# Two-block hybrid transformer forward pass with dense and routed feed-forward layers

A Trainium2 kernel in raw Bass, and a series of changes to it. Each change is traced through the code, then its result is given.

The kernel keeps the residual `xT` in SBUF and runs two stages of layers over it: a printed Python loop unrolls the first, and a `Loop` runs `layer2` for the second. Weight units stream through `raw`, are split by ScalarE and VectorE into `whi` and `wlo`, and for a split unit `mm3` sums three matmuls to regain precision. Each of `pe`, `act` and `dve` is a lane with one semaphore: `did` counts a step, `after` waits for a step of any lane, and `next`, on a `Serial` lane, also waits for the lane's own latest step. PSUM banks are handed over by `claim`, which makes TensorE wait for the step that `empty` recorded. After a `Loop` the counts are advanced by the fixed steps per pass, such as `LAYER_STEPS`.

## The inputs

The reference program's inputs, by name, type and shape:

~~~text
x: float32 [1, 256, 1024]
norm_mix: float32 [2, 1024]
w_in: float32 [2, 1024, 3336]
attn_f_bias: float32 [2, 8]
q_norm_gain: float32 [2, 64]
k_norm_gain: float32 [2, 64]
conv_w: float32 [2, 3, 256]
hgrn_lb_logits: float32 [2, 256]
mix_out_gain: float32 [2, 1024]
w_out: float32 [2, 1024, 1024]
norm_ffn: float32 [2, 1024]
ffn_w_gate: float32 [1, 1024, 3584]
ffn_w_up: float32 [1, 1024, 3584]
ffn_w_down: float32 [1, 3584, 1024]
moe_router_w: float32 [1, 1024, 8]
moe_router_b: float32 [1, 8]
moe_w_gate: float32 [1, 8, 1024, 3584]
moe_w_up: float32 [1, 8, 1024, 3584]
moe_w_down: float32 [1, 8, 3584, 1024]
ln1_g_2: float32 [2, 1024]
w_in_2: float32 [2, 1024, 6048]
a_q_norm_2: float32 [2, 64]
a_k_norm_2: float32 [2, 64]
b_lambda_2: float32 [2, 4, 32]
b_subln_2: float32 [2, 64]
c_q_norm_2: float32 [2, 384]
c_kv_norm_2: float32 [2, 256]
c_w_uq_2: float32 [2, 384, 768]
c_w_ukv_2: float32 [2, 256, 1024]
w_branch_2: float32 [2, 3, 512, 1024]
w_out_2: float32 [2, 1024, 1024]
ln2_g_2: float32 [2, 1024]
w_ff1_2: float32 [2, 1024, 4096]
w_ff2_2: float32 [2, 4096, 1024]
final_g_2: float32 [1024]
~~~

## The kernel

This version passes the check below. Parts that the changes do not touch are left out, as marked.

~~~python
from contextlib import ExitStack
import numpy as np
import concourse.bass as bass
from concourse import mybir
F32 = mybir.dt.float32
F32R = mybir.dt.float32r
ACT = mybir.ActivationFunctionType
ALU = mybir.AluOpType
AX = mybir.AxisListType.X
P = 128
S = 256
NT = S // P
D = 1024
DK = D // P
DEPTH = 2
HD = 64
NH = 8
SLOT = [0, 2, 1, 3]
UNIT = 2048
UC = UNIT // DK
RAW, SPLIT = 3, 3
LEAD = 2
EPS = 1e-6
TINY = 1e-30
LN_CUT = 2.0 ** -60
NEG = -1e30
D_FF = 3584
G1 = D_FF // UC
NE = 8
D_FF2 = 4096
G2 = D_FF2 // UC
LEVELS = 8
U_BLK1 = 2 + 2 + 2 + 3 + 4 + 4
U_FFN = 3 * G1
U_BLK2 = 2 + 1 + 6 + 3 + 2 + 1 + 12 + 6 + 4 + 2 * G2
EXPERT_STEPS = (11, 17, 21)
LAYER_STEPS = (59, 130, 170)
V1 = dict(norm_mix=(0, 8), norm_ffn=(8, 16), mix_gain=(16, 24), qg=(24, 25), kg=(25, 26),
          conv=(26, 32), fbias=(32, 40), wf=(40, 104))
V1N = 104
V2 = dict(ln1=(0, 8), ln2=(8, 16), aq=(16, 17), ak=(17, 18), bsub=(18, 19), cq=(19, 22),
          ckv=(22, 24), lam=(24, 152), lam_init=(152, 153))
V2N = 153
LAMBDA_INIT = [0.8 - 0.6 * float(np.exp(-0.3 * l)) for l in range(DEPTH)]
class Step:
    def __init__(self, sem, value):
        self.sem, self.value = sem, value
class Lane:
    def __init__(self, engine, sem):
        self.engine, self.sem = engine, sem
        self.base, self.count = 0, 0
    def after(self, *steps):
        for step in steps:
            if step is not None:
                self.engine.wait_ge(step.sem, step.value)
    def now(self):
        return Step(self.sem, self.base + self.count)
    def when(self, *steps):
        self.after(*steps)
        return self.engine
    def did(self, instruction):
        instruction.then_inc(self.sem, 1)
        self.count += 1
        return self.now()
class Serial(Lane):
    def next(self, *steps):
        if not (isinstance(self.base, int) and self.base + self.count == 0):
            self.after(self.now())
        self.after(*steps)
        return self.engine
def build(nc, io):
    ctx = ExitStack()
    with ctx:
        def sem(name):
            return ctx.enter_context(nc.semaphore(name))
# ... lines 76 to 82 left out
        def at(name, shape, offset, dtype=F32):
            return nc.alloc_sbuf_tensor_at(name, shape, dtype, offset=offset)
        def rows(shape):
            n = 4
            for x in shape[1:]:
                n *= x
            return (n + 31) // 32 * 32
        def put(name, shape, dtype=F32):
            nonlocal top
            t = at(name, shape, top, dtype)
            top += rows(shape)
            return t
        raw = [put(f"raw{i}", [P, UNIT]) for i in range(RAW)]
        whi = [put(f"whi{i}", [P, UNIT], F32R) for i in range(SPLIT)]
        wlo = [put(f"wlo{i}", [P, UNIT], F32R) for i in range(SPLIT)]
        xT = put("xT", [P, DK, S])
        slow_raw = at("slow_raw", [P, UNIT], top)
        hT = put("hT", [P, DK, S])
        at_hhi, at_hlo = top, top + rows([P, DK, S])
        hhi = put("hhi", [P, DK, S], F32R)
        hlo = put("hlo", [P, DK, S], F32R)
        v1 = put("v1", [P, DEPTH, V1N])
        v2 = put("v2", [P, DEPTH, V2N])
        vx = put("vx", [P, 8 + 64 + 8 + 64])
        selT = put("selT", [16, DK, P])
        ident = put("ident", [P, P])
        ones = put("ones", [P, P])
        zero = put("zero", [P, 512])
        epsc = put("epsc", [P, 1])
        rs = put("rs", [16, S])
        small = put("small", [P, 512])
        rstd = small[:, 0:S]
        selw = put("selw", [P, DK, 16])
        stat = put("stat", [P, 4, 8])
        at_overflow = put("overflow", [1, 1], mybir.dt.int32)
        at_pms = put("pms", [P, S], F32R)
        iota = put("iota", [P, P])
        arena = top
        class Region:
            def __init__(self, start):
                self.top = start
            def put(self, name, shape, dtype=F32):
                t = at(name, shape, self.top, dtype)
                self.top += rows(shape)
                return t
        PS = ctx.enter_context(nc.psum_tensor("PS", [P, 8, 512], F32))
        emptied = [None] * 8
        def banks(b, n):
            return PS[:, b:b + n, :].rearrange("p b c -> p (b c)")
        def claim(b, n=1):
            for step in {id(s): s for s in emptied[b:b + n] if s is not None}.values():
                pe.after(step)
        def empty(b, n, step):
            for i in range(b, b + n):
                emptied[i] = step
            return step
        class Stream:
            def __init__(self, raw, lead, raw_landed, used, first_unit=0, used0=0):
                self.raw, self.lead, self.raw_landed, self.used = raw, lead, raw_landed, used
                self.first_unit, self.used0 = first_unit, used0
                self.base = self.n = self.k0 = self.rounds = 0
# ... lines 144 to 148 left out
            def at(self):
                return self.base + self.n
            def taken(self):
                return Step(self.used, self.at() + self.used0)
        class Split(Stream):
            def prepare(self, u, k):
# ... lines 155 to 158 left out
                landed, count = self.load(u, k)
                nc.scalar.wait_ge(landed, count)
                if not first:
                    nc.scalar.wait_ge(unit_used, u - SPLIT + 1)
                nc.scalar.activation(whi[s][:], self.raw[k % RAW][:], ACT.Copy).then_inc(hi_ready, 1)
                nc.vector.wait_ge(hi_ready, u + 1)
                nc.vector.tensor_tensor(wlo[s][:], self.raw[k % RAW][:], whi[s][:].bitcast(F32),
                                        ALU.subtract).then_inc(lo_ready, 1)
            def take(self):
                self.prepare(self.at() + LEAD, self.k0 + self.n + LEAD)
                nc.tensor.wait_ge(lo_ready, self.at() + 1)
                self.n += 1
                s = (self.k0 + self.n - 1) % SPLIT
                return whi[s], wlo[s]
        class Whole(Stream):
            def take(self):
                nc.sync.wait_ge(self.used, self.at() + self.used0)
                landed, count = self.load(self.at(), self.k0 + self.n)
                nc.tensor.wait_ge(landed, count)
                self.n += 1
                return self.raw[0], None
        stream = main = Split(raw, LEAD, raw_landed, unit_used)
        def take():
            return stream.take()
        def release(mm):
            mm.then_inc(stream.used, 1)
            return stream.taken()
        class Loop:
            def __init__(self, n, steps, units):
                self.n, self.steps, self.units = n, steps, units
# ... lines 189 to 201 left out
            def __exit__(self, *a):
# ... lines 203 to 206 left out
                for x, (b, c), k in zip((pe, act, dve), self.old, self.steps):
                    x.base, x.count = b, c + self.n * k
                stream.base, stream.n, stream.k0, stream.rounds = self.at
                stream.n += self.n * self.units
        n_loaded = 0
        def fetch(dst, src):
            nonlocal n_loaded
            nc.sync.dma_start(dst, src).then_inc(loaded, 16)
            n_loaded += 1
        def fetched():
            return Step(loaded, 16 * n_loaded)
        x_loaded = sem("x_loaded")
        nc.sync.dma_start(xT[:], io["xT"]).then_inc(x_loaded, 16)
        nc.sync.dma_start(v1[:], io["v1"]).then_inc(x_loaded, 16)
        dve.did(dve.next().memset(ones[:], 1.0))
        dve.did(dve.next().memset(zero[:], 0.0))
        dve.did(dve.next().memset(epsc[:], EPS))
        act.after(dve.now())
        pe.after(dve.now())
        for u in range(LEAD):
            main.prepare(u, u)
        fetch(v2[:], io["v2"])
        fetch(vx[:], io["vx"])
        fetch(selT[:], io["selT"])
        fetch(ident[:], io["ident"])
        fetch(selw[:], io["selw"])
        fetch(iota[:], io["iota"])
        for lane in (pe, act, dve):
            lane.after(Step(x_loaded, 32))
        def mm3(out, a_hi, a_lo, b_hi, b_lo, start, stop):
            if b_lo is None:
                nc.tensor.matmul(out, a_hi.bitcast(F32), b_hi, start=start, stop=False, skip_group_check=True)
                return nc.tensor.matmul(out, a_lo.bitcast(F32), b_hi, start=False, stop=stop,
                                        skip_group_check=True)
            nc.tensor.matmul(out, a_hi, b_hi, start=start, stop=False, skip_group_check=True)
            nc.tensor.matmul(out, a_hi, b_lo, start=False, stop=False, skip_group_check=True)
            return nc.tensor.matmul(out, a_lo, b_hi, start=False, stop=stop, skip_group_check=True)
        def split(hi, lo, src, *after):
            act.did(act.next(*after).activation(hi, src, ACT.Copy))
            return dve.did(dve.next(act.now(), *after).tensor_tensor(lo, src, hi.bitcast(F32), ALU.subtract))
        h_ready = [None] * (DK // 2)
        x_added = [None] * (DK // 2)
        def unit_T(bank, hi, lo, nk=DK, cols=UC, width=P, *after):
            w_hi, w_lo = take()
            claim(bank)
            pe.after(*after)
            wh = w_hi[:, 0:nk * cols].rearrange("p (k c) -> p k c", k=nk)
            wl = w_lo[:, 0:nk * cols].rearrange("p (k c) -> p k c", k=nk)
            for f in range(2):
                for k in range(nk):
                    if hi is hhi and k % 2 == 0 and h_ready[k // 2]:
                        pe.after(h_ready[k // 2])
                        h_ready[k // 2] = None
                    mm = mm3(PS[0:width, bank, f * S:(f + 1) * S], wh[:, k, f * width:(f + 1) * width],
                             wl[:, k, f * width:(f + 1) * width], hi[:, k, :], lo[:, k, :],
                             k == 0, k == nk - 1)
            return release(mm)
        def unit_tok(bank, hi, lo, *after):
            w_hi, w_lo = take()
            claim(bank)
            pe.after(*after)
            wh = w_hi[:].rearrange("p (k c) -> p k c", k=DK)
            wl = w_lo[:].rearrange("p (k c) -> p k c", k=DK)
            for t in range(NT):
                for k in range(DK):
                    ts = slice(t * P, (t + 1) * P)
                    mm = mm3(PS[:, bank, t * UC:(t + 1) * UC], hi[:, k, ts], lo[:, k, ts],
                             wh[:, k, :], wl[:, k, :], k == 0, k == DK - 1)
            return release(mm)
        fillers = []
        def fill(n=1):
            for _ in range(min(n, len(fillers))):
                fillers.pop(0)()
        SUMS = 6
        def group_rstd(src, nt, sel_of, rows_, scale, sq, *after):
            act.did(act.next(*after).activation(sq, src, ACT.Square))
            squared = act.now()
            fill()
            claim(SUMS)
            pe.after(squared)
            for t in range(nt):
                mm = nc.tensor.matmul(PS[0:rows_, SUMS, 0:S], sel_of(t), sq[:, t, :],
                                      start=t == 0, stop=t == nt - 1)
            pe.did(mm)
            act.did(act.next(pe.now(), dve.now()).activation(rs[0:rows_, :], PS[0:rows_, SUMS, 0:S], ACT.Sqrt,
                                                  bias=epsc[0:rows_, :], scale=scale))
            empty(SUMS, 1, act.now())
            dve.did(dve.next(act.now()).reciprocal(rs[0:rows_, :], rs[0:rows_, :]))
            spread_ready = dve.now()
            fill()
            pe.after(spread_ready)
        def apply_rstd(dst, src, nt, selT_of, rows_, gain, banks4):
            for t0 in range(0, nt, 2):
                b = banks4[(t0 // 2) % len(banks4)]
                n = min(2, nt - t0)
                claim(b)
                for t in range(t0, t0 + n):
                    mm = nc.tensor.matmul(PS[:, b, (t - t0) * S:(t - t0 + 1) * S], selT_of(t), rs[0:rows_, :],
                                          start=True, stop=True)
                pe.did(mm)
                for t in range(t0, t0 + n):
                    dve.did(dve.when(pe.now()).scalar_tensor_tensor(
                        out=dst[:, t, :], in0=src[:, t, :], scalar=gain(t),
                        in1=PS[:, b, (t - t0) * S:(t - t0 + 1) * S], op0=ALU.mult, op1=ALU.mult))
                empty(b, 1, dve.now())
            return dve.now()
        def whole_norm(gain, split_it=True):
            claim(SUMS)
            n = DK // 2
            for j in range(n):
                act.did(act.when(x_added[j]).activation(hT[:, 2 * j:2 * j + 2, :], xT[:, 2 * j:2 * j + 2, :],
                                                        ACT.Square))
                pe.after(act.now())
                for t in (2 * j, 2 * j + 1):
                    mm = nc.tensor.matmul(PS[:, SUMS, 0:S], ones[:], hT[:, t, :], start=t == 0, stop=t == DK - 1)
            pe.did(mm)
            act.did(act.next(pe.now(), dve.now()).activation(rstd, PS[:, SUMS, 0:S], ACT.Sqrt,
                                                             bias=epsc[:], scale=1.0 / D))
            empty(SUMS, 1, act.now())
            dve.did(dve.next(act.now()).reciprocal(rstd, rstd))
            dve.after(dve.now())
            halved = []
            for j in range(n + 1):
                if j < n:
                    for t in (2 * j, 2 * j + 1):
                        ins = nc.vector.scalar_tensor_tensor(out=hT[:, t, :], in0=xT[:, t, :], scalar=gain(t),
                                                             in1=rstd, op0=ALU.mult, op1=ALU.mult)
                    dve.did(ins)
                    if split_it:
                        act.did(act.when(dve.now()).activation(hhi[:, 2 * j:2 * j + 2, :],
                                                               hT[:, 2 * j:2 * j + 2, :], ACT.Copy))
                        halved.append(act.now())
                if j and split_it:
                    ts = slice(2 * j - 2, 2 * j)
                    h_ready[j - 1] = dve.did(dve.when(halved[j - 1]).tensor_tensor(
                        hlo[:, ts, :], hT[:, ts, :], hhi[:, ts, :].bitcast(F32), ALU.subtract))
            x_added[:] = [None] * n
        def norm_to_h(gain):
            whole_norm(gain)
        def pe_idle():
            return None if isinstance(stream.at(), int) and stream.at() == 0 else stream.taken()
        def settle():
            steps = [x.now() for x in (pe, act, dve)] + [pe_idle()]
            for lane in (pe, act, dve):
                lane.after(*steps)
            for b in range(8):
                emptied[b] = None
            h_ready[:] = x_added[:] = [None] * (DK // 2)
        def add_to_x(tile0, bank, step):
            out = xT[:, tile0:tile0 + 2, :].rearrange("p t s -> p (t s)")
            x_added[tile0 // 2] = dve.did(dve.next(step).tensor_tensor(out, out, PS[:, bank, :], ALU.add))
            return empty(bank, 1, dve.now())
        def project_to_x(hi, lo, ready):
            for j in range(DK // 2):
                step = unit_T(j, hi, lo, DK, UC, P, ready)
                add_to_x(2 * j, j, step)
        class Job:
            def __init__(self, pair, keys=S, bias=None, less=None, value=None, place=None, dst=None,
                         decay=None):
                self.pair = pair
                self.keys = keys
                self.decay = decay
                self.bias = bias
                self.less = less
                self.value = value
                self.place = place
                self.dst = dst
        PB = 4
        def attention(jobs, pbs, pts, stat):
            N = len(jobs)
            turned, ready, scored, copied, used, buf, ptb = ([None] * N for _ in range(7))
            turns = [0]
            def score(n):
                j, b, pb, w = jobs[n], 2 * (n % 2), pbs[n % PB], jobs[n].keys
                sp = PS[:, b:b + 2, :].rearrange("p b (h k) -> p b h k", h=2)
                m, z = stat[:, n % PB, 0:4], stat[:, n % PB, 4:8]
                free = turned[n - PB + (jobs[n - PB].value is None)] if n >= PB else None
                claim(b, 2)
                for i in range(4):
                    q, k = j.pair(i)
                    out = sp[:, i // 2, i % 2, 0:w]
                    mm = nc.tensor.matmul(out, q, k, start=True, stop=j.decay is None)
                    if j.decay:
                        mm = nc.tensor.matmul(out, *j.decay(i), start=False, stop=True)
                pe.did(mm)
                dve.after(pe.now(), free)
# ... lines 393 to 498 left out
        E = rh.put("E", [P, 2, LEVELS, P])
# ... lines 500 to 502 left out
        rkt = rh.put("rkt", [P, NT, S])
        lf = rh.put("lf", [P, NT, S])
        lf2 = rh.put("lf2", [P, NT, S])
        aT = rh.put("aT", [P, NT, 512])
        cy = rh.put("cy", [P, 2, S])
        aX = hT[:, 2:4, :].rearrange("p t s -> p (t s)")
        am = hT[:, 0:2, :].rearrange("p t s -> p (t s)")
        ry = Region(rw.top)
        yhi = ry.put("yhi", [P, DK, S], F32R)
# ... lines 512 to 514 left out
        ahi = [rf.put(f"ahi{i}", [P, 2, S], F32R) for i in range(2)]
        alo = [rf.put(f"alo{i}", [P, 2, S], F32R) for i in range(2)]
        fin = ra.top, rh.top, ry.top
        assert max(fin) <= nc.sbuf_usable_end, (fin, nc.sbuf_usable_end)
        for name in ("tri", "cmask", "bsum", "lmask", "onehot"):
            fetch(dict(tri=tri, cmask=cmask, bsum=bsum, lmask=lmask, onehot=onehot)[name][:], io[name])
        fetch(lbw[:], io["lbw"])
        def lower_bounds():
            a, b = lbw[:, 0, :], lbw[:, 1, :]
            m, t = pb1[0][:, 0, :], pb1[0][:, 1, :]
            v = lambda out, x, y, op: dve.did(dve.next().tensor_tensor(out, x, y, op))
            v(m, a, b, ALU.max)
            v(a, a, m, ALU.subtract)
            v(b, b, m, ALU.subtract)
            act.did(act.next(dve.now()).activation(lbw[:], lbw[:], ACT.Exp))
            dve.after(act.now())
            v(t, a, b, ALU.add)
            dve.did(dve.next().reciprocal(t, t))
            v(a, a, t, ALU.mult)
            v(b, b, t, ALU.mult)
            v(lbl[:, 0, :], a, a, ALU.subtract)
            v(t, a, b, ALU.add)
            v(lbl[:, 1, :], t, a, ALU.subtract)
            dve.did(dve.next().tensor_scalar(lbw[:], lbl[:], -1.0, 1.0, ALU.mult, ALU.add))
        def vec1(l, name):
            a, b = V1[name]
            return v1[:, l, a:b]
        def head_norm(buf, nt, gain, sq, *after):
            group_rstd(buf, nt, lambda t: selw[:, t, :], 16, 1.0 / HD, sq, *after)
            return apply_rstd(buf, buf, nt, lambda t: selT[:, t, :], 16, gain, [4, 5])
        def evacuate(dst, bank, step, scale=1.0, func=ACT.Copy, *after):
            act.did(act.when(step, *after).activation(dst, PS[:, bank, :], func, scale=scale))
            return empty(bank, 1, act.now())
        def pair(t, i):
            return t[:, 2 * i:2 * i + 2, :].rearrange("p t s -> p (t s)")
        def forget_decay(l):
            wf = vec1(l, "wf").rearrange("p (k h) -> p k h", k=DK)
            claim(6)
            pe.after(dve.now())
            for t in range(NT):
# ... lines 555 to 583 left out
        def flat(t):
            return t[:].rearrange("p t s -> p (t s)")
        def by_unit(unit, dst, scale=1.0, func=ACT.Copy):
            def run():
                step = unit(7, hhi, hlo)
                act.did(act.when(step).activation(dst, PS[:, 7, :], func, scale=scale))
                empty(7, 1, act.now())
            fillers.append(run)
        def forgetting_attention(l):
            for i in range(4):
                evacuate(pair(qkT, i), 4 + i % 2, unit_T(4 + i % 2, hhi, hlo))
            projected = act.now()
            for i in range(2):
                b = 4 + i
                step = unit_tok(b, hhi, hlo)
                act.did(act.when(step).activation(
                    vtok[:, :, i * UC:(i + 1) * UC], PS[:, b, :].rearrange("p (t c) -> p t c", t=NT), ACT.Copy))
                empty(b, 1, act.now())
            for dst in (cx, cb, cc1):
                by_unit(unit_T, flat(dst))
            by_unit(unit_T, flat(rq), func=ACT.Silu)
            by_unit(unit_tok, flat(zf))
            by_unit(unit_tok, flat(ri))
            by_unit(unit_T, flat(rgs), func=ACT.Silu)
            qs = small[:, 500:501]
            dve.did(dve.next().tensor_scalar(qs, vec1(l, "qg"), HD ** -0.5, None, ALU.mult))
            dve.after(dve.now(), act.now())
            if l == 0:
                for lane in (pe, act, dve):
                    lane.after(fetched())
                lower_bounds()
            forget_decay(l)
            head_norm(qkT[:], 8, lambda t: qs if t < 4 else vec1(l, "kg"), hT[:], dve.now(), pe.now())
            pe.after(dve.now(), act.now())
            jobs = []
            for t in range(NT):
                for c in range(2):
                    def head(i, c=c):
                        return 4 * c + SLOT[i]
                    def operands(i, t=t, head=head):
                        h = head(i)
                        lo = HD * (h % 2)
                        return (qkT[lo:lo + HD, h // 2, t * P:(t + 1) * P],
                                qkT[lo:lo + HD, 4 + h // 2, 0:(t + 1) * P])
                    jobs.append(Job(
                        operands, keys=(t + 1) * P,
                        decay=lambda i, t=t, head=head: (onehot[:, head(i), :], nd[:, 0:(t + 1) * P]),
                        bias=lambda i, t=t, head=head: (dq[:, t, head(i):head(i) + 1], cmask[:, t, 0:(t + 1) * P]),
                        value=lambda i, b, head=head: vtok[:, b, head(i) * HD:(head(i) + 1) * HD],
                        place=lambda i: (HD * (SLOT[i] % 2), SLOT[i] // 2),
                        dst=yT[:, 2 * c:2 * c + 2, t * P:(t + 1) * P]))
            attention(jobs, pb1, pt1, stat)
            fill(len(fillers))
        def short_conv(l):
            w = vec1(l, "conv").rearrange("p (t j) -> p t j", t=2)
            dve.did(dve.next(act.now()).memset(cu[:, :, 0:2], 0.0))
            dve.did(dve.next().tensor_tensor(cu[:, :, 2:2 + S], cc1[:], cx[:], ALU.mult))
            for t in range(2):
                dve.did(dve.next().tensor_scalar(cy[:, t, :], cu[:, t, 0:S], w[:, t, 0:1], None, ALU.mult))
                for j in (1, 2):
                    dve.did(dve.next().scalar_tensor_tensor(
                        out=cy[:, t, :], in0=cu[:, t, j:j + S], scalar=w[:, t, j:j + 1],
                        in1=cy[:, t, :], op0=ALU.mult, op1=ALU.add))
            dve.did(dve.next().tensor_tensor(pair(yT, 2), flat(cb), flat(cy), ALU.mult))
        def hgrn(l):
            act.after(dve.now())
            act.did(act.next().activation(flat(lf), flat(zf), ACT.Sigmoid))
            act.did(act.next().activation(flat(rkt), flat(zf), ACT.Sigmoid, scale=-1.0))
            lb = lbl[:, l, :].unsqueeze(1).to_broadcast([P, NT, S])
            om = lbw[:, l, :].unsqueeze(1).to_broadcast([P, NT, S])
            dve.did(dve.next(act.now()).tensor_tensor(lf[:], lf[:], om, ALU.mult))
            dve.did(dve.next().tensor_tensor(lf[:], lf[:], lb, ALU.add))
            dve.did(dve.next().tensor_tensor(rkt[:], rkt[:], om, ALU.mult))
            dve.did(dve.next().tensor_scalar(lf2[:], lf[:], TINY, 1.0 / LN_CUT, ALU.max, ALU.mult))
            dve.did(dve.next().tensor_scalar(lf2[:], lf2[:], 1.0, None, ALU.min))
            dve.did(dve.next().tensor_scalar(lf[:], lf[:], LN_CUT, None, ALU.max))
            act.did(act.next(dve.now()).activation(lf[:], lf[:], ACT.Ln))
            act.did(act.next().activation(lf2[:], lf2[:], ACT.Ln))
            dve.did(dve.next(act.now()).tensor_tensor(lf[:], lf[:], lf2[:], ALU.add))
            claim(6)
            pe.after(dve.now())
            kp = PS[:, 6, :].rearrange("p (g s) -> p g s", g=2)
            for g in range(2):
                for t in range(NT):
                    mm = nc.tensor.transpose(kp[:, g, t * P:(t + 1) * P], rkt[:, t, g * P:(g + 1) * P], ident[:])
            pe.did(mm)
            act.did(act.next(pe.now()).activation(flat(rk), PS[:, 6, :], ACT.Copy))
            empty(6, 1, act.now())
            for t in range(NT):
                claim(0, 4)
                pe.after(dve.now())
                for g in range(2):
                    for c in range(2):
                        mm = nc.tensor.matmul(PS[:, 2 * g + c, :], lf[:, t, g * P:(g + 1) * P],
                                              bsum[:, t, c * 512:(c + 1) * 512], start=True, stop=True)
                pe.did(mm)
                act.did(act.next(pe.now(), dve.now()).activation(
                    E[:].rearrange("p g l s -> p (g l s)"), banks(0, 4), ACT.Exp))
                empty(0, 4, act.now())
                for g in range(2):
                    over = lambda x: x[:, g, t * P:(t + 1) * P].unsqueeze(1).to_broadcast([P, LEVELS, P])
                    dve.did(dve.next(act.now(), pe.now()).tensor_tensor(qe[:, g, :, :], E[:, g, :, :], over(rq), ALU.mult))
                    dve.did(dve.next().tensor_tensor(ke[:, t, g, :, :], E[:, g, :, :], over(rk), ALU.mult))
                ready = dve.now()
                for v in range(LEVELS):
                    b = v % 2 * 2
                    claim(b, 2)
                    pe.after(ready)
                    for h in range(4):
                        lo, g = HD * (h % 2), h // 2
                        ks = ke[lo:lo + HD, t, g, v, :] if v < LEVELS - 1 else rk[lo:lo + HD, g, t * P:(t + 1) * P]
                        qs = qe[lo:lo + HD, g, v, :] if v < LEVELS - 1 else rq[lo:lo + HD, g, t * P:(t + 1) * P]
                        mm = nc.tensor.matmul(PS[:, b + h % 2, g * P:(g + 1) * P], ks, qs, start=True, stop=True)
                    pe.did(mm)
                    mask = lmask[:, v, :].unsqueeze(1).unsqueeze(1).to_broadcast([P, 2, 2, P])
                    dst = aT[:, t, :] if v == 0 else am
                    dve.did(dve.next(pe.now()).tensor_tensor(
                        dst.rearrange("p (b g s) -> p b g s", b=2, g=2),
                        PS[:, b:b + 2, 0:2 * P].rearrange("p b (g s) -> p b g s", g=2), mask, ALU.mult))
                    empty(b, 2, dve.now())
                    if v:
                        dve.did(dve.next().tensor_tensor(aT[:, t, :], aT[:, t, :], am[:], ALU.add))
                if t:
                    claim(4, 2)
# ... lines 708 to 730 left out
        def mixer_out(l):
            g = vec1(l, "mix_gain")
            head_norm(yT[:], DK, lambda t: g[:, t:t + 1], hT[:], dve.now())
            dve.did(dve.next().tensor_tensor(pair(yT, 3), pair(yT, 3), rgs[:].rearrange("p t s -> p (t s)"), ALU.mult))
            ready = split(yhi[:], ylo[:], yT[:], dve.now(), pe.now())
            project_to_x(yhi, ylo, ready)
        def open_sums():
# ... lines 738 to 741 left out
            pe.did(mm)
        def down(a_hi, a_lo, ready):
            w_hi, w_lo = take()
            pe.after(ready)
# ... lines 746 to 751 left out
        def close_sums(step):
            for b in range(4):
                add_to_x(2 * b, b, step)
# ... lines 755 to 765 left out
        def swiglu(groups, steps):
            open_sums()
            ready = swiglu_up(0)
            emptied[4:8] = [emptied[4], emptied[5], None, None]
            n = (groups - 2) // 2
            with Loop(n, steps, 6) as i:
                settled = [pe_idle(), act.now(), dve.now()]
                for b in range(4, 8):
                    emptied[b] = None
                emptied[4] = settled[1]
                emptied[6], emptied[7] = settled[1], settled[2]
                emptied[5] = settled[2]
                used_a[0] = used_a[1] = None
                r1 = swiglu_up(1)
                used_a[0] = down(ahi[0], alo[0], settled[2])
                r0 = swiglu_up(0)
                used_a[1] = down(ahi[1], alo[1], r1)
            done = pe_idle()
            used_a[0] = used_a[1] = done
            for b in range(4, 8):
                emptied[b] = dve.now()
            r1 = swiglu_up(1)
            down(ahi[0], alo[0], dve_settled(r1))
            close_sums(down(ahi[1], alo[1], r1))
        def dve_settled(step):
            return step
# ... lines 792 to 848 left out
        GF = 512
        GE = D_FF // GF
# ... lines 851 to 923 left out
        ACC, GATE, UP = 0, 4, 5
        OUT = (2, 3, 6, 7)
# ... lines 926 to 932 left out
        def expert_places(e):
            act.did(act.next(pe.now(), pe_idle()).activation(
                pms[:], pm[:, bass.ds(e, 1), :].rearrange("p a s -> p (a s)").bitcast(F32), ACT.Copy))
        def group_up(gate_free, up_free, sil_free):
# ... lines 937 to 952 left out
            return dve.now()
        def group_turn(ready):
            pe.after(ready)
            for f in range(GF // P):
# ... lines 957 to 978 left out
        def take_out(step):
            act.did(act.next(step).activation(ohi[:], banks(ACC, 2), ACT.Copy))
            dve.did(dve.next(act.now(), step).tensor_tensor(olo[:], banks(ACC, 2), ohi[:].bitcast(F32), ALU.subtract))
        def scatter(out_act, out_dve):
            pe.after(out_act, out_dve)
            for q, b in enumerate(OUT):
# ... lines 985 to 991 left out
                dve.did(dve.next(pe.now()).tensor_tensor(dst, dst, PS[:, b, :], ALU.add))
        def back(lane, n):
            return Step(lane.sem, lane.base + lane.count - n)
        def groups_of_expert():
# ... lines 996 to 1021 left out
        def routed_ffn():
# ... lines 1023 to 1027 left out
            experts()
            settle()
            for engine in (nc.sync, nc.gpsimd):
                engine.wait_ge(dve.sem, dve.base + dve.count)
            flag = nc.values_load(overflow[0:1, 0:1], min_val=0, max_val=1,
                                  skip_runtime_bounds_check_because="it is the result of a comparison")
            with nc.If(flag > 0):
                kept = [(x.sem, x.base, x.count) for x in (pe, act, dve)]
                for x, name in zip((pe, act, dve), ("pe", "act", "dve")):
                    x.sem, x.base, x.count = sem(f"overflow_{name}_steps"), 0, 0
                stream = Whole([slow_raw], 0, [sem("overflow_landed")], sem("overflow_used"),
                               first_unit=moe_start, used0=1)
                open_acc().then_inc(stream.used, 1)
                pe.did(open_acc())
                act.did(act.next(pe.now()).activation(small[:, 440:441], gates[:, 0:1], ACT.Copy))
                dve.did(dve.next(act.now()).tensor_copy(small[:, 441:442], gates[:, 0:1]))
                gather(1)
                experts()
                settle()
                nc.sync.wait_ge(dve.sem, dve.base + dve.count)
                stream = main
                for x, (a, b, c) in zip((pe, act, dve), kept):
                    x.sem, x.base, x.count = a, b, c
            settle()
        def vec1_of(l, name):
            g = vec1(l, name)
            return lambda t: g[:, t:t + 1]
        for l in range(1 if io.get("stop") == 1 else DEPTH):
            norm_to_h(vec1_of(l, "norm_mix"))
            forgetting_attention(l)
            pe.after(act.now(), dve.now())
            act.after(pe.now())
            dve.after(pe.now(), act.now())
            short_conv(l)
            act.after(dve.now())
            hgrn(l)
            dve.after(act.now())
            mixer_out(l)
            norm_to_h(vec1_of(l, "norm_ffn"))
            if l % 2 == 0:
                swiglu(G1, (0, 4, 4))
            else:
                router()
                routed_ffn()
        if io.get("stop") in (1, 2):
            nc.sync.wait_ge(dve.sem, dve.base + dve.count)
            nc.sync.dma_start(io["out"], xT[:]).then_inc(stored, 16)
            nc.sync.wait_ge(stored, 16)
            return
        settle()
        c2 = Region(arena)
        rope_in = {n: c2.put(n, io[n].shape) for n in ("cosA", "sinA", "rotA", "cosB", "sinB", "rotB",
# ... lines 1080 to 1121 left out
        def vec2(name):
            return vl[:, V2[name][0]:V2[name][1]]
        def column(name, n=1):
            return lambda t: vec2(name)[:, (t if n > 1 else 0):(t if n > 1 else 0) + 1]
# ... lines 1126 to 1141 left out
        def four_heads(t, c, operands, value, y_tiles, **more):
            return Job(lambda i: operands(4 * c + SLOT[i], t), value=lambda i, b: value(4 * c + SLOT[i], b),
                       place=lambda i: (HD * (SLOT[i] % 2), SLOT[i] // 2),
                       dst=y2[:, y_tiles + 2 * c:y_tiles + 2 * c + 2, t * P:(t + 1) * P], **more)
# ... lines 1146 to 1177 left out
                    def head(i, c=c):
                        return 4 * (i // 2) + 2 * c + i % 2
                    def operands(i, t=t, head=head):
                        h, lo = head(i), HD * (i // 2)
                        return qa[lo:lo + HD, h % 4, t * P:(t + 1) * P], qa[lo:lo + HD, 4, :]
# ... lines 1183 to 1204 left out
                        def operands(h, t, part=part):
                            lo = HD * (h % 2) + 32 * part
                            return qkb[lo:lo + 32, h // 2, t * P:(t + 1) * P], qkb[lo:lo + 32, 4 + h // 2, :]
# ... lines 1208 to 1217 left out
        NOPE, ROT = 64, 32
        QW = NOPE + ROT
# ... lines 1220 to 1270 left out
        def merge():
            ready = split(y2hi[:], y2lo[:], y2[:], act.now(), pe.now())
            for jj in range(2):
                for n in range(3):
                    b = 4 + 2 * ((3 * jj + n) % 2)
                    w_hi, w_lo = take()
                    claim(b, 2)
                    pe.after(ready)
                    wh, wl = (w[:].rearrange("p (k c) -> p k c", k=4) for w in (w_hi, w_lo))
                    for f in range(4):
                        for k in range(4):
                            mm = mm3(PS[:, b + f // 2, f % 2 * S:(f % 2 + 1) * S],
                                     wh[:, k, f * P:(f + 1) * P], wl[:, k, f * P:(f + 1) * P],
                                     y2hi[:, 4 * n + k, :], y2lo[:, 4 * n + k, :], k == 0, k == 3)
                    step = release(mm)
                    for i in range(2):
                        dst = pair(mg, 2 * jj + i)
                        dve.did(dve.next(step).tensor_tensor(
                            dst if n == 0 else gs[i][:], pair(sg, 4 * n + 2 * jj + i), PS[:, b + i, :], ALU.mult))
                        empty(b + i, 1, dve.now())
                        if n:
                            dve.did(dve.next().tensor_tensor(dst, dst, gs[i][:], ALU.add))
            project_to_x(mhi, mlo, split(mhi[:], mlo[:], mg[:], dve.now(), pe.now()))
        used_b = [None] * 3
        def relu_up(i):
# ... lines 1296 to 1298 left out
            dve.did(dve.next(act.now()).tensor_tensor(rl[i][:], rl[i][:], rl[i][:], ALU.mult))
            return split(bhi[i][:], blo[i][:], rl[i][:].rearrange("p (t s) -> p t s", t=2), dve.now(), used_b[i])
        def relu_ffn(steps):
            open_sums()
            ready = relu_up(0)
            with Loop((G2 - 1) // 3, steps, 6):
                before_act, before_dve = act.now(), dve.now()
                for b in range(4, 7):
                    emptied[b] = before_act
                for j in range(3):
                    used_b[j] = None
                r = before_dve
                for j in range(3):
                    r2 = relu_up((j + 1) % 3)
                    used_b[j] = down(bhi[j], blo[j], r)
                    r = r2
            close_sums(down(bhi[0], blo[0], dve.now()))
        def layer2(l):
            settle()
            src = v2[:, bass.ds(l, 1), :].rearrange("p a c -> p (a c)")
            dve.did(dve.next().tensor_copy(vl[:], src))
            norm_to_h(column("ln1", 8))
            branch_a()
            settle()
            branch_b()
            settle()
            branch_c()
            settle()
            merge()
            norm_to_h(column("ln2", 8))
            relu_ffn((0, 6, 6))
        if io.get("stop") == 3:
            layer2(0)
            final = xT
        else:
            with Loop(DEPTH, LAYER_STEPS, U_BLK2) as l:
                layer2(l)
            settle()
            whole_norm(lambda t: vx[:, t:t + 1], split_it=False)
            final = hT
        nc.sync.wait_ge(dve.sem, dve.base + dve.count)
        nc.sync.dma_start(io["out"], final[:]).then_inc(stored, 16)
        nc.sync.wait_ge(stored, 16)
def constants():
    f = np.float32
    s, t = np.arange(P)[:, None], np.arange(S)[None, :]
    c = {}
    c["tri"] = np.stack([(s + b * P <= t) for b in range(NT)], 1).astype(f)
# ... lines 1347 to 1360 left out
    def angles(pos, dim, theta):
        inv = (f(theta) ** (-np.arange(0, dim, 2, dtype=f) / f(dim))).astype(f)
        return (pos.astype(f)[:, None] * inv[None, :]).astype(f).T
# ... lines 1364 to 1374 left out
    spans = dict(A=(P, [(a + o, g) for a in (0, 64) for o, g in ((0, row), (32, col))]),
                 B=(P, [(a, angles(pos, 8, 500000.0)) for a in range(0, P, 32)]),
                 C=(96, [(64, angles(pos, 32, 10000.0))]))
# ... lines 1378 to 1394 left out
def by_part(v):
    return np.moveaxis(v.reshape(*v.shape[:-1], -1, P), -1, 0)
def k_units(w, cols=UC):
    K, N = w.shape
    return w.reshape(K // P, P, N // cols, cols).transpose(2, 1, 0, 3).reshape(N // cols, P, -1)
def down_units(w):
    return w.reshape(-1, 2, P, w.shape[1]).transpose(0, 2, 1, 3).reshape(-1, P, 2 * w.shape[1])
def pipelined(up, dn):
    out = [up[0]]
    for g in range(len(up) - 1):
        out += [up[g + 1], dn[g:g + 1]]
    return out + [dn[-1:]]
# ... lines 1407 to 1476 left out
def kernel(_stop=0, **inputs):
# ... lines 1478 to 1481 left out
    io = {k: nc.dram_tensor(f"in_{k}", a.shape, F32, kind="ExternalInput").ap() for k, a in arrays.items()}
    io["out"] = nc.dram_tensor("out_T", (P, DK, S), F32, kind="ExternalOutput").ap()
# ... lines 1484 to 1490 left out
~~~

## The check

Each version is built for the chip and then run in the instruction-level simulator with its race detector on. The run must end, and the outputs must be finite and agree with the reference within bounds. A version can fail by a data race (a PSUM bank conflict among them), a semaphore race, a deadlock, NaN or inf, wrong values, a read of memory that it has not written, or a refusal by the build. The simulator fills memory that was never written with NaN and refuses most reads of bytes that still belong to an earlier tile.

## Change 1, to the kernel above

~~~diff
--- before.py
+++ after.py
@@ -34,7 +34,7 @@
 U_FFN = 3 * G1
 U_BLK2 = 2 + 1 + 6 + 3 + 2 + 1 + 12 + 6 + 4 + 2 * G2
 EXPERT_STEPS = (11, 17, 21)
-LAYER_STEPS = (59, 130, 170)
+LAYER_STEPS = (67, 118, 172)
 V1 = dict(norm_mix=(0, 8), norm_ffn=(8, 16), mix_gain=(16, 24), qg=(24, 25), kg=(25, 26),
           conv=(26, 32), fbias=(32, 40), wf=(40, 104))
 V1N = 104
@@ -111,7 +111,6 @@
         epsc = put("epsc", [P, 1])
         rs = put("rs", [16, S])
         small = put("small", [P, 512])
-        rstd = small[:, 0:S]
         selw = put("selw", [P, DK, 16])
         stat = put("stat", [P, 4, 8])
         at_overflow = put("overflow", [1, 1], mybir.dt.int32)
@@ -244,8 +243,6 @@
         def split(hi, lo, src, *after):
             act.did(act.next(*after).activation(hi, src, ACT.Copy))
             return dve.did(dve.next(act.now(), *after).tensor_tensor(lo, src, hi.bitcast(F32), ALU.subtract))
-        h_ready = [None] * (DK // 2)
-        x_added = [None] * (DK // 2)
         def unit_T(bank, hi, lo, nk=DK, cols=UC, width=P, *after):
             w_hi, w_lo = take()
             claim(bank)
@@ -254,9 +251,6 @@
             wl = w_lo[:, 0:nk * cols].rearrange("p (k c) -> p k c", k=nk)
             for f in range(2):
                 for k in range(nk):
-                    if hi is hhi and k % 2 == 0 and h_ready[k // 2]:
-                        pe.after(h_ready[k // 2])
-                        h_ready[k // 2] = None
                     mm = mm3(PS[0:width, bank, f * S:(f + 1) * S], wh[:, k, f * width:(f + 1) * width],
                              wl[:, k, f * width:(f + 1) * width], hi[:, k, :], lo[:, k, :],
                              k == 0, k == nk - 1)
@@ -310,39 +304,12 @@
                         in1=PS[:, b, (t - t0) * S:(t - t0 + 1) * S], op0=ALU.mult, op1=ALU.mult))
                 empty(b, 1, dve.now())
             return dve.now()
-        def whole_norm(gain, split_it=True):
-            claim(SUMS)
-            n = DK // 2
-            for j in range(n):
-                act.did(act.when(x_added[j]).activation(hT[:, 2 * j:2 * j + 2, :], xT[:, 2 * j:2 * j + 2, :],
-                                                        ACT.Square))
-                pe.after(act.now())
-                for t in (2 * j, 2 * j + 1):
-                    mm = nc.tensor.matmul(PS[:, SUMS, 0:S], ones[:], hT[:, t, :], start=t == 0, stop=t == DK - 1)
-            pe.did(mm)
-            act.did(act.next(pe.now(), dve.now()).activation(rstd, PS[:, SUMS, 0:S], ACT.Sqrt,
-                                                             bias=epsc[:], scale=1.0 / D))
-            empty(SUMS, 1, act.now())
-            dve.did(dve.next(act.now()).reciprocal(rstd, rstd))
-            dve.after(dve.now())
-            halved = []
-            for j in range(n + 1):
-                if j < n:
-                    for t in (2 * j, 2 * j + 1):
-                        ins = nc.vector.scalar_tensor_tensor(out=hT[:, t, :], in0=xT[:, t, :], scalar=gain(t),
-                                                             in1=rstd, op0=ALU.mult, op1=ALU.mult)
-                    dve.did(ins)
-                    if split_it:
-                        act.did(act.when(dve.now()).activation(hhi[:, 2 * j:2 * j + 2, :],
-                                                               hT[:, 2 * j:2 * j + 2, :], ACT.Copy))
-                        halved.append(act.now())
-                if j and split_it:
-                    ts = slice(2 * j - 2, 2 * j)
-                    h_ready[j - 1] = dve.did(dve.when(halved[j - 1]).tensor_tensor(
-                        hlo[:, ts, :], hT[:, ts, :], hhi[:, ts, :].bitcast(F32), ALU.subtract))
-            x_added[:] = [None] * n
+        def whole_norm(dst, src, gain, sq, *after):
+            group_rstd(src[:], DK, lambda t: ones[:, 0:1], 1, 1.0 / D, sq, *after)
+            return apply_rstd(dst, src, DK, lambda t: ones[0:1, :], 1, gain, [4, 5])
         def norm_to_h(gain):
-            whole_norm(gain)
+            whole_norm(hT, xT, gain, hT[:], dve.now(), pe_idle())
+            pe.after(split(hhi[:], hlo[:], hT[:], dve.now()))
         def pe_idle():
             return None if isinstance(stream.at(), int) and stream.at() == 0 else stream.taken()
         def settle():
@@ -351,15 +318,14 @@
                 lane.after(*steps)
             for b in range(8):
                 emptied[b] = None
-            h_ready[:] = x_added[:] = [None] * (DK // 2)
         def add_to_x(tile0, bank, step):
             out = xT[:, tile0:tile0 + 2, :].rearrange("p t s -> p (t s)")
-            x_added[tile0 // 2] = dve.did(dve.next(step).tensor_tensor(out, out, PS[:, bank, :], ALU.add))
+            dve.did(dve.next(step).tensor_tensor(out, out, PS[:, bank, :], ALU.add))
             return empty(bank, 1, dve.now())
         def project_to_x(hi, lo, ready):
             for j in range(DK // 2):
-                step = unit_T(j, hi, lo, DK, UC, P, ready)
-                add_to_x(2 * j, j, step)
+                step = unit_T(4 + j % 4, hi, lo, DK, UC, P, ready)
+                add_to_x(2 * j, 4 + j % 4, step)
         class Job:
             def __init__(self, pair, keys=S, bias=None, less=None, value=None, place=None, dst=None,
                          decay=None):
@@ -1054,6 +1020,7 @@
             return lambda t: g[:, t:t + 1]
         for l in range(1 if io.get("stop") == 1 else DEPTH):
             norm_to_h(vec1_of(l, "norm_mix"))
+            pe.after(dve.now())
             forgetting_attention(l)
             pe.after(act.now(), dve.now())
             act.after(pe.now())
@@ -1063,7 +1030,9 @@
             hgrn(l)
             dve.after(act.now())
             mixer_out(l)
+            act.after(dve.now())
             norm_to_h(vec1_of(l, "norm_ffn"))
+            pe.after(dve.now())
             if l % 2 == 0:
                 swiglu(G1, (0, 4, 4))
             else:
@@ -1325,7 +1294,9 @@
             branch_c()
             settle()
             merge()
+            settle()
             norm_to_h(column("ln2", 8))
+            settle()
             relu_ffn((0, 6, 6))
         if io.get("stop") == 3:
             layer2(0)
@@ -1334,7 +1305,7 @@
             with Loop(DEPTH, LAYER_STEPS, U_BLK2) as l:
                 layer2(l)
             settle()
-            whole_norm(lambda t: vx[:, t:t + 1], split_it=False)
+            whole_norm(hT, xT, lambda t: vx[:, t:t + 1], hT[:], dve.now())
             final = hT
         nc.sync.wait_ge(dve.sem, dve.base + dve.count)
         nc.sync.dma_start(io["out"], final[:]).then_inc(stored, 16)
~~~

The change replaces the pairwise `whole_norm` with one built from `group_rstd` and `apply_rstd`, drops `h_ready` and `x_added` for coarser waits, moves `project_to_x` to banks 4 to 7 and resets `LAYER_STEPS`. Two things are to be checked: whether `LAYER_STEPS` equals the steps each lane counts in one `layer2` pass, and whether every read of `xT`, `hhi` and `hlo` waits for its last write.

The removed `whole_norm` with its split counts 1 TensorE step, 9 ScalarE steps (four `Square`, one `Sqrt`, four `Copy`) and 9 VectorE steps (one reciprocal, four for `hT`, four for `hlo`). The new `norm_to_h` counts 1 + 4, 2 + 1 and 1 + 8 + 1. `layer2` calls it twice, and `settle` and the bank move count nothing. One pass therefore changes by +8, -12 and +2, which takes (59, 130, 170) to (67, 118, 172), the new `LAYER_STEPS`.

`xT` is loaded under `Step(x_loaded, 32)`, two loads of 16, and later written on VectorE, as by `add_to_x`. The `Square` receives `dve.now()` through `act.next(*after)`. The `scalar_tensor_tensor` reads follow a reciprocal issued by `dve.next`, which waits for VectorE's own last step. `split` writes `hlo` after waiting for the `hhi` step, and `pe.after(split(hhi[:], hlo[:], hT[:], dve.now()))` holds TensorE for both. `pe_idle()` delays the overwrite until earlier matmuls have read the old values. Both places hold.

Verdict: it passes the check.

Result: the version passed the check.

## Change 2, on top of change 1

~~~diff
--- before.py
+++ after.py
@@ -1030,9 +1030,7 @@
             hgrn(l)
             dve.after(act.now())
             mixer_out(l)
-            act.after(dve.now())
             norm_to_h(vec1_of(l, "norm_ffn"))
-            pe.after(dve.now())
             if l % 2 == 0:
                 swiglu(G1, (0, 4, 4))
             else:
~~~

The change removes the two explicit waits on VectorE's latest step that stood before and after the `norm_ffn` call of `norm_to_h`. Two things are to be checked: whether the `Square` in `group_rstd` still waits for the last `add_to_x` write to `xT`, and whether TensorE still waits for `hhi` and `hlo` before the feed-forward matmuls read them.

`mixer_out` ends in `project_to_x`, whose four `add_to_x` calls are the last VectorE steps counted before the norm. `norm_to_h` evaluates `dve.now()` at its call, so the value is the count after the fourth `add_to_x`. `group_rstd` passes it to `act.next(*after)` in front of the `Square`. The deleted `act.after(dve.now())` named that same count, and no ScalarE instruction stood between the two. The `Square` still waits for the last write of `xT`.

The last line of `norm_to_h` is `pe.after(split(hhi[:], hlo[:], hT[:], dve.now()))`. `split` returns the VectorE step that wrote `hlo`, and that instruction waited for `act.now()`, the step that wrote `hhi`. No VectorE step is counted between that line and the deleted `pe.after(dve.now())`, so the two waits carried one value. The same step also lies behind the reads of banks 4 and 5 in `apply_rstd`. TensorE enters `swiglu` or `router` with `hhi` and `hlo` complete.

Verdict: it passes the check.

Result: the version passed the check.

## Change 3, on top of change 1

~~~diff
--- before.py
+++ after.py
@@ -243,6 +243,8 @@
         def split(hi, lo, src, *after):
             act.did(act.next(*after).activation(hi, src, ACT.Copy))
             return dve.did(dve.next(act.now(), *after).tensor_tensor(lo, src, hi.bitcast(F32), ALU.subtract))
+        h_ready = [None] * (DK // 2)
+        x_added = [None] * (DK // 2)
         def unit_T(bank, hi, lo, nk=DK, cols=UC, width=P, *after):
             w_hi, w_lo = take()
             claim(bank)
@@ -1020,7 +1022,6 @@
             return lambda t: g[:, t:t + 1]
         for l in range(1 if io.get("stop") == 1 else DEPTH):
             norm_to_h(vec1_of(l, "norm_mix"))
-            pe.after(dve.now())
             forgetting_attention(l)
             pe.after(act.now(), dve.now())
             act.after(pe.now())
~~~

The change defines the lists `h_ready` and `x_added` again and removes the TensorE wait on VectorE that followed `norm_to_h` for `norm_mix`. Two things are to be checked: whether the wait on `split` inside `norm_to_h` covers the last writes of `hhi` and `hlo` before `unit_T` reads them, and whether no remaining code depends on the contents of the two lists.

In `norm_to_h` the `Copy` into `hhi` is issued by `act.next(*after)` with `after` equal to `dve.now()`, the last of the eight `apply_rstd` steps. The subtraction into `hlo` is issued by `dve.next(act.now(), *after)`, so it starts after the `hhi` step. Its own step is what `split` returns and what `pe.after` waits for. Nothing counts a VectorE step between this wait and the deleted `pe.after(dve.now())`, so the deleted wait named the same value. `unit_T` in `forgetting_attention` reads `hhi` and `hlo` after both writes, and its `claim` of banks 4 and 5 names still earlier VectorE steps.

`h_ready` and `x_added` are two Python lists of DK // 2 = 4 entries, each `None`. In the version it starts from neither name exists, and that version passes the check, so none of its lines that run looks either one up. The diff adds the two definitions and no use. They emit no instruction, wait or step, and the lane counts stay as `LAYER_STEPS` expects.

Verdict: it passes the check.

Result: the version passed the check.

## Change 4, on top of change 1

~~~diff
--- before.py
+++ after.py
@@ -324,8 +324,8 @@
             return empty(bank, 1, dve.now())
         def project_to_x(hi, lo, ready):
             for j in range(DK // 2):
-                step = unit_T(4 + j % 4, hi, lo, DK, UC, P, ready)
-                add_to_x(2 * j, 4 + j % 4, step)
+                step = unit_T(j, hi, lo, DK, UC, P, ready)
+                add_to_x(2 * j, j, step)
         class Job:
             def __init__(self, pair, keys=S, bias=None, less=None, value=None, place=None, dst=None,
                          decay=None):
~~~

The change makes `project_to_x` accumulate in PSUM banks 0 to 3 instead of 4 to 7, with `add_to_x` reading the same banks. Two things are to be checked: whether `emptied[0:4]` covers the last reads of those banks when `unit_T` claims them in `mixer_out` and `merge`, and whether the next writers of banks 0 to 3, such as `open_sums`, wait for the `add_to_x` reads.

The last printed PSUM reads in the level loop of `hgrn` are VectorE's: `empty(b, 2, dve.now())` records v = 6 for banks 0 and 1 and v = 7 for banks 2 and 3. In `mixer_out`, `unit_T` also executes `pe.after(ready)`. `ready` is the VectorE step of `split`, issued by `dve.next(act.now(), *after)`, so every ScalarE and VectorE step counted before it is complete. In `merge` the matmuls use banks 4 to 7, and `project_to_x` again gets a `ready` from `split`. Each claim of banks 0 to 3 therefore follows their last readers.

`add_to_x` waits for its unit's `release` and reads bank j; each of the four banks is used once per call. After `mixer_out` comes `norm_to_h` on banks 4 to 6, then `pe.after(dve.now())`, whose count lies past all four `add_to_x` steps. After `merge` the same is done by `settle()`, before `relu_ffn`. `open_sums` thus finds banks 0 to 3 read out. The lane counts do not depend on the bank number.

Verdict: it passes the check.

Result: the version passed the check.

## Change 5, to the kernel above

~~~diff
--- before.py
+++ after.py
@@ -645,8 +645,7 @@
                         out=cy[:, t, :], in0=cu[:, t, j:j + S], scalar=w[:, t, j:j + 1],
                         in1=cy[:, t, :], op0=ALU.mult, op1=ALU.add))
             dve.did(dve.next().tensor_tensor(pair(yT, 2), flat(cb), flat(cy), ALU.mult))
-        def hgrn(l):
-            act.after(dve.now())
+        def decays(l):
             act.did(act.next().activation(flat(lf), flat(zf), ACT.Sigmoid))
             act.did(act.next().activation(flat(rkt), flat(zf), ACT.Sigmoid, scale=-1.0))
             lb = lbl[:, l, :].unsqueeze(1).to_broadcast([P, NT, S])
@@ -660,6 +659,7 @@
             act.did(act.next(dve.now()).activation(lf[:], lf[:], ACT.Ln))
             act.did(act.next().activation(lf2[:], lf2[:], ACT.Ln))
             dve.did(dve.next(act.now()).tensor_tensor(lf[:], lf[:], lf2[:], ALU.add))
+        def hgrn(l):
             claim(6)
             pe.after(dve.now())
             kp = PS[:, 6, :].rearrange("p (g s) -> p g s", g=2)
~~~

The change moves the first part of `hgrn`, which computes `lf` and `rkt`, into a new function `decays` and drops the opening `act.after(dve.now())`. Two things are to be checked: whether the ScalarE work that remains is ordered after the VectorE steps it depends on, and whether `lf` and `rkt` hold the layer's values when the matmuls and transposes of `hgrn` read them.

The main loop issues `act.after(dve.now())` directly before `hgrn(l)`, and no VectorE step is counted in between, so the dropped wait named the same value. The `Copy` into `rk` waits for `pe.now()`, and the `Exp` waits for `pe.now()` and `dve.now()`. The printed ScalarE work that remains is ordered.

All the printed writes of `lf` and `rkt`, from the two `Sigmoid` activations to the final add of `lf2`, now stand inside `decays`. The diff defines `decays` and adds no call; the layer loop calls `short_conv(l)` and then `hgrn(l)`. `rkt` thus reaches its transposes unwritten; a transpose that meets unwritten fill carries NaN onward, which ends nothing by itself.

The matmul on `lf[:, t, g * P:(g + 1) * P]` then reads a buffer of 2 * 256 * 4 = 2048 bytes per partition that no instruction has written as `lf`. `max(fin)` compares the region tops, because the regions share arena bytes across phases. Bytes that `lf` never wrote can therefore still belong to an earlier tile of another region, and the simulator refuses such a read; a chip would use stale data.

Verdict: it reads memory that it has not written, or goes out of bounds.

Result: the version read memory that it had not written, or went out of bounds.

~~~text
RuntimeError: Attempt to read data for sbuf tensor lf_139 (id: 68) accessed memory that's potentially conflicting with
  - nd_130 (line 84, 
~~~

## Change 6, to the kernel above

~~~diff
--- before.py
+++ after.py
@@ -670,11 +670,12 @@
             act.did(act.next(pe.now()).activation(flat(rk), PS[:, 6, :], ACT.Copy))
             empty(6, 1, act.now())
             for t in range(NT):
-                claim(0, 4)
+                b = 4 * t
+                claim(b, 4)
                 pe.after(dve.now())
                 for g in range(2):
                     for c in range(2):
-                        mm = nc.tensor.matmul(PS[:, 2 * g + c, :], lf[:, t, g * P:(g + 1) * P],
+                        mm = nc.tensor.matmul(PS[:, b + 2 * g + c, :], lf[:, t, g * P:(g + 1) * P],
                                               bsum[:, t, c * 512:(c + 1) * 512], start=True, stop=True)
                 pe.did(mm)
                 act.did(act.next(pe.now(), dve.now()).activation(
~~~

The change makes the `bsum` matmuls of `hgrn` claim and write four PSUM banks from `4 * t`, while the `Exp` and `empty` lines stay as printed. Two things are to be checked: whether `banks(0, 4)` names the banks that the matmuls of the same `t` wrote, and whether `claim` and `empty` keep banks 4 to 7 free of conflicting accesses.

For t = 0, `b` is 0 and the matmuls fill banks 0 to 3, which the `Exp` reads through `banks(0, 4)`. For t = 1, `b` is 4: the four matmuls write banks 4 to 7, and the `Exp` still reads banks 0 to 3. By the printed lines those hold leftovers of t = 0. The level loop wrote columns 0 to 255 of banks 0 and 1 at v = 6 and of banks 2 and 3 at v = 7. Columns 256 to 511 keep the old `bsum` sums, since `start=True` clears written-bits and not data (the Trainium skill, "PSUM — Partial Sum Buffer"). In `E`, levels 0, 1, 4 and 5 become exponentials of raw scores, and levels 2, 3, 6 and 7 those of the first token tile's decays.

`claim(b, 4)` at t = 1 waits for the steps recorded for banks 4 to 7, such as the `rk` copy from bank 6. `empty(0, 4, act.now())` marks the banks that `Exp` really read. No engine collides here. The wrong `E` is multiplied into `qe` and `ke` for the second 128 tokens, so their attention weights are wrong.

Verdict: it gives wrong values.

Result: the version gave wrong values.

~~~text
output 0 (1, 256, 1024): relative error 1.013e+00 (under 2e-2 is asked for); farthest at (0, 218, 317): 6.447874546051025 for -6.559423446655273
~~~

## Change 7, on top of change 1

~~~diff
--- before.py
+++ after.py
@@ -1020,7 +1020,6 @@
             return lambda t: g[:, t:t + 1]
         for l in range(1 if io.get("stop") == 1 else DEPTH):
             norm_to_h(vec1_of(l, "norm_mix"))
-            pe.after(dve.now())
             forgetting_attention(l)
             pe.after(act.now(), dve.now())
             act.after(pe.now())
~~~

The change removes the TensorE wait on VectorE's latest step that stood between `norm_to_h` for `norm_mix` and `forgetting_attention`. Two things are to be checked: whether `pe.after(split(...))` inside `norm_to_h` covers the last writes of `hhi` and `hlo`, and whether `claim` in `unit_T` holds TensorE until `apply_rstd` has finished reading banks 4 and 5.

`split` issues the `hhi` copy with `act.next(*after)`, where `after` is the `dve.now()` taken after `apply_rstd`. It then issues the `hlo` subtraction with `dve.next(act.now(), *after)` and returns that step. `pe.after(split(hhi[:], hlo[:], hT[:], dve.now()))` is the last line of `norm_to_h`. The deleted line asked for `dve.now()` directly afterwards, with no VectorE step counted between, so it repeated one value. TensorE's first read of `hhi` and `hlo` comes after both writes.

`apply_rstd` with `[4, 5]` and nt = 8 uses bank 4 for tiles 0, 1, 4 and 5 and bank 5 for tiles 2, 3, 6 and 7. `empty(b, 1, dve.now())` leaves `emptied[4]` at the step of tile 5 and `emptied[5]` at the step of tile 7. `unit_T(4 + i % 2, hhi, hlo)` calls `claim(bank)` before its matmuls, so TensorE waits for those steps. Both are also earlier than the `hlo` step already waited for. Bank 6, read by the `Sqrt`, carries its own `empty(SUMS, 1, act.now())`. Every access keeps its order.

Verdict: it passes the check.

Result: the version passed the check.
